# A change to a kernel

A Trainium2 kernel in raw Bass. Each change is traced through the code before it is run; then its result is given, and at the end why.

## The inputs

From the reference program:

~~~python
D_MODEL = 1024
BATCH = 1
SEQ = 256
DEPTH = 2
N_MIXERS = 4
EPS = 1e-6
Q_BLOCK = 128
CHUNK = 128
MLA_HEADS = 8
MLA_NOPE = 128
MLA_ROPE = 64
MLA_V = 128
MLA_Q_LORA = 384
MLA_KV_LORA = 256
ROPE_THETA = 10000.0
DIFF_HEADS = 8
DIFF_HD = D_MODEL // (2 * DIFF_HEADS)
MLSTM_HEADS = 8
MLSTM_QK = D_MODEL // 2 // MLSTM_HEADS
MLSTM_V = D_MODEL // MLSTM_HEADS
RET_HEADS = D_MODEL // 256
RET_QK = 256
RET_V = 2 * D_MODEL // RET_HEADS
FFN_HIDDEN = 2816
CONV_W = 3
DEPTH_2 = 1
ATT_HEADS = 8
ATT_HEAD_DIM = 128
ATT_WIDTH = ATT_HEADS * ATT_HEAD_DIM
MOBA_BLOCK = 256
MOBA_TOPK = 3
Q_CHUNK = 128
ROPE_THETA_2 = 500000.0
ROPE_DIM = ATT_HEAD_DIM // 4
GDN_HEADS = 8
GDN_KDIM = 128
GDN_VDIM = 128
GDN_KWIDTH = GDN_HEADS * GDN_KDIM
GDN_VWIDTH = GDN_HEADS * GDN_VDIM
CONV_WIDTH = 4
GDN_CHUNK = 64
NEG = -1e30
IN_COLS = int(sum(IN_SPLITS))
IN_OFFSETS = [int(o) for o in np.cumsum(IN_SPLITS)[:-1]]
_drawn_inputs = setup_inputs
def setup_inputs(seed=0):
    out = dict(first_inputs(seed))
    for name, value in second_inputs(seed + 1).items():
        if name != "x":
            out[name + "_2"] = value
    return out
def setup_inputs(seed=0):
    import zlib
    import numpy as np
    out = dict(_drawn_inputs(seed))
    spreads = {}
    factors = {'ffn_conv_b': 3.934, 'diff_subln_g': 4.383, 'gdn_norm_w_2': 3.041, 'post_norm_w_2': 2.798}
    for name, (base, spread) in spreads.items():
        noise = np.random.default_rng([zlib.crc32(name.encode()), seed]).standard_normal(out[name].shape)
        drawn = base * np.exp(spread * noise) if base else spread * noise
        out[name] = __import__('jax').numpy.asarray(drawn.astype(out[name].dtype))
    for name, factor in factors.items():
        out[name] = (out[name] * factor).astype(out[name].dtype)
    return out
~~~

## The kernel

This version passes the check below. Parts that the changes do not touch are left out, as marked.

~~~python
from contextlib import ExitStack
import math
import numpy as np
import concourse.bass as bass
from concourse import mybir
F32 = mybir.dt.float32
F32R = mybir.dt.float32r
ALU = mybir.AluOpType
ACT = mybir.ActivationFunctionType
AX = mybir.AxisListType
P = 128
TOK = 256
NT = TOK // P
D = 1024
KB = D // P
EPS = 1e-6
HEADS = 8
FFN = 2816
FFN_STEPS = FFN // (2 * P)
PAIRS = HEADS // 2
MLA_QL, MLA_KVL, MLA_ROPE, MLA_NOPE = 384, 256, 64, 128
MLA_QB, MLA_KVB = MLA_QL // P, MLA_KVL // P
MLA_SCALE = (MLA_NOPE + MLA_ROPE) ** -0.5
MLA_DOWN = MLA_QL + MLA_KVL + MLA_ROPE
# ... lines 25 to 29 left out
class Phase:
    def __init__(self, name, widths, count, gpsimd_low=(), lagging=(), lag=1):
        self.name, self.widths, self.count, self.gpsimd_low, self.lagging = name, widths, count, gpsimd_low, lagging
        self.lag = lag
        self.base = {}
def phases():
    every = {k: 1024 for k in range(6)}
    four = {k: 1024 for k in range(4)}
    ph = dict(
        down_a=Phase("down_a", {k: MLA_DOWN for k in range(6)}, 1),
        down_b=Phase("down_b", {k: MLA_DOWN for k in range(2)}, 1),
        mla=Phase("mla", {0: MLA_QB * 256, 1: MLA_KVB * 256, 2: 1024}, HEADS, lagging=(2,)),
        ffn0=Phase("ffn0", every, FFN_STEPS, (3,), (5,)),
        diff=Phase("diff", {k: 1024 for k in (2, 0, 1, 3)}, HEADS, (1, 3), (3,), 2),
        ffn1=Phase("ffn1", every, FFN_STEPS, (3,), (5,)),
        gates=Phase("gates", {4: KB * 16}, 1),
        gdn=Phase("gdn", {k: 1024 for k in range(3)}, HEADS, (0, 1, 2)),
# ... lines 47 to 52 stand in the diff
        for k in p.widths:
            p.base[k] = used[k]
            used[k] += p.count
# ... lines 56 to 62 stand in the diff
    VEC[name] = (sum(w for _, w in VEC.values()), width)
for _n, _w in (("q_gain", MLA_QB), ("kv_gain", MLA_KVB), ("sub_gain", 1),
               ("gdn_gain", 1), ("norm_scale", 8), ("power", 8), ("conv", HEADS * 12), ("ffn_conv", 2 * FFN_STEPS * 16),
# ... lines 66 to 101 left out
        both = np.concatenate([co, co], 1), np.concatenate([-si, si], 1)
# ... lines 103 to 113 left out
def lay_out(a):
# ... lines 115 to 144 left out
    def chunks(name, parts):
        for slot, x in parts.items():
            out[f"w_{name}_{slot}"] = np.ascontiguousarray(x).reshape(x.shape[0] * P, -1)
    down = np.concatenate([f["mla_w_dq"][0], f["mla_w_dkv"][0]], 1).reshape(KB, P, MLA_DOWN)
    chunks("down_a", {k: down[k:k + 1] for k in range(6)})
    chunks("down_b", {k: down[6 + k:7 + k] for k in range(2)})
    def rows(w):
        return w.reshape(-1, P, D)
# ... lines 153 to 158 left out
    for layer in range(2):
# ... lines 160 to 171 left out
    chunks("gdn", {n: heads(part(4 + n), P) for n in range(3)})
    chunks("gdnz", {3 + n: heads(part(7), P)[n::2] for n in range(2)})
    o = 8 * D
    chunks("gates", {4: w_in[:, o:o + 16].reshape(KB, P, 16).transpose(1, 0, 2)[None]})
# ... lines 176 to 182 stand in the diff
    ctx = ExitStack()
    scope = [ctx]
    def sb(name, shape, dt=F32):
        return scope[-1].enter_context(nc.sbuf_tensor(name, shape, dt))
# ... lines 187 to 190 left out
    def sem(name):
        return ctx.enter_context(nc.semaphore(name))
    def sems(prefix, names):
        return {n: sem(f"{prefix}_{n}") for n in names.split()}
    raw = [sb(f"raw{k}", [P, 1024]) for k in range(5)]
    high = [sb(f"high{k}", [P, 1024], F32R) for k in range(5)]
    low = [sb(f"low{k}", [P, 1024], F32R) for k in range(5)]
# ... lines 198 to 204 left out
    xh = sb("xh", [P, KB, TOK], F32R)
    xl = sb("xl", [P, KB, TOK], F32R)
# ... lines 207 to 215 left out
    acc = ctx.enter_context(nc.psum_tensor("acc", [P, 4, 512], F32))
    work = ctx.enter_context(nc.psum_tensor("work", [P, 4, 512], F32))
    W = [work[:, k, :] for k in range(4)]
# ... lines 219 to 221 left out
    def vcol(name, at=0, width=None):
# ... lines 223 to 233 left out
    high_done = [sem(f"high_done{k}") for k in range(6)]
    low_done = [sem(f"low_done{k}") for k in range(6)]
    used = [sem(f"used{k}") for k in range(6)]
    def load(sp, p, k, i):
        n, w = p.base[k] + i, p.widths[k]
        src = dram[f"w_{p.name}_{k}"]
        if not (isinstance(n, int) and n == 0):
            sp.wait_ge(low_done[k], n)
        at = slice(i * P, (i + 1) * P) if isinstance(i, int) else bass.ds(i * P, P)
        sp.dma_start(raw[k][:, 0:w], src[at, :]).then_inc(landed[k], 16)
# ... lines 244 to 249 left out
    def split_low(eng, is_gpsimd, p, k, i):
        n, w = p.base[k] + i, p.widths[k]
        if (k in p.gpsimd_low) != is_gpsimd:
            return
        eng.wait_ge(high_done[k], n + 1)
        eng.tensor_tensor(low[k][:, 0:w], raw[k][:, 0:w], high[k][:, 0:w], ALU.subtract).then_inc(low_done[k], 1)
    def refill(split, p, k, i):
        if not (isinstance(i, int) and i == p.count - 1):
            return split(p, k, i + 1)
        for q in p.after:
            if k in q.widths:
                return split(q, k, 0)
    def first_of_next(split, p):
        for q in p.after:
            for k in q.widths:
                if k not in p.widths:
                    split(q, k, 0)
    def hi_of(act):
        return lambda p, k, i: split_high(act, p, k, i)
    def lo_of(eng, is_gpsimd=False):
        return lambda p, k, i: split_low(eng, is_gpsimd, p, k, i)
    def chunk_ready(pe, p, k, i):
        pe.wait_ge(low_done[k], p.base[k] + i + 1)
# ... lines 273 to 280 left out
    def project_t(pe, out, k, width=P, offset=0, x=None, blocks=KB, arriving=None):
        x = x or (xh, xl)
        for b in range(blocks):
            if arriving is not None and b % 4 == 0:
                pe.wait_ge(n_["xl"], 4 * arriving + 2 + b // 2)
            o = b * width + offset
            last = mm3(pe, out, wslot(k, o, o + P), (x[0][:, b, :], x[1][:, b, :]), b == 0, b == blocks - 1)
        return last
    def rows_of_tile(pe, t, k, oh, ol, start, stop):
        for half in range(2):
            c = half * 512
            last = mm3(pe, acc[:, 2 * t + half, :], (oh[:, t * P:(t + 1) * P], ol[:, t * P:(t + 1) * P]),
                       wslot(k, c, c + 512), start, stop)
        return last
    def rows_out(pe, k, oh, ol, start, stop):
# ... lines 296 to 304 stand in the diff
        def __call__(self, ins):
            ins.then_inc(self.s, 1)
            self.k += 1
            assert self.k <= self.per
            self.eng.wait_ge(self.s, self.at + self.k)
    def over(eng, count, body, peel_end=1):
# ... lines 311 to 316 left out
    n_ = sems("n", "hid sq mean root hn turned xh xl gain")
    h = sems("h", "qkev s mx sm e p pt ptev vev pv oh ol rope roped turned turned_ev")
    DIFF_SEEN, ATT_SEEN = HEADS, 2 * HEADS
    q_ = sems("q", "acc sq mean root upd gain")
    def evac_split_act(act, items, banks, base, s, turned=None):
        for p, (src, gain, h, l, bank) in enumerate(items):
# ... lines 323 to 328 left out
        for p, (src, gain, h, l, bank) in enumerate(items):
            dve.wait_ge(s["xh"], base + p + 1)
            dve.scalar_tensor_tensor(l, src, gain, h, ALU.mult, ALU.subtract).then_inc(s["xl"], 1)
# ... lines 332 to 335 left out
    def spin(pe, bank, count):
        for _ in range(count):
            pe.matmul(bank, ident, cst("dist"), start=True, stop=True)
    def pre_pe(pe, n):
# ... lines 340 to 342 left out
        for t in range(NT):
            for half in range(2):
                pe.wait_ge(n_["hn"], 4 * n + 2 * t + half + 1)
                for b in range(4):
                    at = (4 * half + b) * P
# ... lines 348 to 351 left out
    def cols(half):
        return slice(512 * half, 512 * half + 512)
    def pre_square(act, n, t):
        for half in range(2):
# ... lines 356 to 363 left out
        for half in range(2):
# ... lines 365 to 378 left out
        for half in range(2):
# ... lines 380 to 393 left out
        for half in (0, 1):
# ... lines 395 to 403 left out
        for half in (1, 0):
# ... lines 405 to 430 left out
        for half in range(2):
            post_add(dve, n, 0, half)
        post_mean(dve, n, 1)
        for half in range(2):
# ... lines 435 to 449 left out
        for half in range(2):
# ... lines 451 to 489 left out
    oh, ol = sb("oh", [P, TOK], F32R), sb("ol", [P, TOK], F32R)
# ... lines 491 to 503 left out
        for src, bank, half in ((0, 0, 0), (1, 0, 1), (2, 1, 0), (3, 1, 1), (4, 2, 0), (5, 2, 1)):
# ... lines 505 to 517 left out
        split = hi_of(act)
# ... lines 519 to 540 left out
        split = lo_of(dve)
# ... lines 542 to 567 left out
    def mla_pe(pe):
# ... lines 569 to 588 left out
        def head(i):
            pe.wait_ge(h["qkev"], i + 1)
            pe.wait_ge(h["roped"], i + 1)
            first = isinstance(i, int) and i == 0
# ... lines 593 to 615 left out
            pe.wait_ge(h["vev"], i + 1)
# ... lines 617 to 621 left out
        head(0)
        head(1)
# ... lines 624 to 632 stand in the diff
            act.wait_ge(m["qk"], j + 1)
            act.activation(q_sb[:], W[0][:, 0:TOK], ACT.Copy)
            act.activation(k_sb[:], W[0][:, TOK:2 * TOK], ACT.Copy).then_inc(h["qkev"], 1)
        def head(i):
            first = isinstance(i, int) and i == 0
# ... lines 638 to 649 left out
            if more:
                refill(split, ph["mla"], 0, i + 1)
# ... lines 652 to 657 stand in the diff
        over(act, HEADS, head, 2)
    def mla_dve(dve):
        split = lo_of(dve)
        def rotate_queries(j):
            dve.wait_ge(used[1], ph["mla"].base[1] + j + 1)
            dve.tensor_tensor(qr_t[:], W[1][:, 0:TOK], cst("mla_rot"), ALU.mult).then_inc(h["roped"], 1)
        def take_values(j):
            if not (isinstance(j, int) and j == 0):
                dve.wait_ge(h["pv"], j)
            dve.tensor_copy(v_sb[:], W[1][:, TOK:2 * TOK].rearrange("p (t c) -> p t c", t=NT)).then_inc(h["vev"], 1)
        def head(i):
            first = isinstance(i, int) and i == 0
            more = not (isinstance(i, int) and i == HEADS - 1)
            chain = Chain(dve, h["sm"], 2, i)
# ... lines 672 to 684 stand in the diff
                rotate_queries(i + 1)
                take_values(i + 1)
            dve.wait_ge(h["oh"], i + 1)
            dve.tensor_tensor(ol[:], W[3][:, 0:TOK], oh[:], ALU.subtract).then_inc(h["ol"], 1)
# ... lines 689 to 691 left out
    f = [sems(f"f{j}", "g_mid v_mid g_tap v_tap gelu h32 hh hl") for j in range(2)]
# ... lines 693 to 696 left out
    hh = [sb(f"hh{j}", [P, TOK], F32R) for j in range(2)]
    hl = [sb(f"hl{j}", [P, TOK], F32R) for j in range(2)]
    def ffn_pe(pe, layer):
        p = (ph["ffn0"], ph["ffn1"])[layer]
        done = layer * FFN_STEPS
        def up(j, i):
            for gate, bank in ((1, 2 * j), (0, 2 * j + 1)):
                chunk_ready(pe, p, bank, i)
                if not (isinstance(i, int) and i + done == 0):
                    pe.wait_ge(f[j]["g_tap"] if gate else f[j]["v_tap"], 2 * (i + done))
                first = isinstance(i, int) and i == 0 and j == 0 and gate
                project_t(pe, W[bank][:, 0:TOK], bank, arriving=2 * layer + 1 if first else None).then_inc(used[bank], 1)
        def down(j, i, start=False, stop=False):
            chunk_ready(pe, p, 4 + j, i)
# ... lines 711 to 725 stand in the diff
    def ffn_act(act, layer):
        p = (ph["ffn0"], ph["ffn1"])[layer]
        done = layer * FFN_STEPS
        split = hi_of(act)
        def block(j, i, between):
            late = j == 1 and isinstance(i, int) and i == FFN_STEPS - 1
            for value in range(2):
                bank, s = 2 * j + value, f[j]
                act.wait_ge(used[bank], p.base[bank] + i + 1)
                if value and not (isinstance(i, int) and i + done == 0):
                    act.wait_ge(s["h32"], i + done)
                act.activation((cg, cv)[value][j][:], W[bank][:, 0:TOK], ACT.Identity,
                               scale=ffn_taps(layer, i, j, value, 1, 0),
                               bias=ffn_taps(layer, i, j, value, 3, 0)).then_inc((s["g_mid"], s["v_mid"])[value], 1)
                if not late:
# ... lines 741 to 746 stand in the diff
            act.activation(hh[j][:], h32[j][:], ACT.Copy).then_inc(f[j]["hh"], 1)
            if late:
                for bank in (2 * j, 2 * j + 1):
                    refill(split, p, bank, i)
# ... lines 751 to 760 stand in the diff
    def ffn_dve(dve, layer):
        p = (ph["ffn0"], ph["ffn1"])[layer]
        done = layer * FFN_STEPS
        split = lo_of(dve)
        def block(j, i):
            last_step = isinstance(i, int) and i == FFN_STEPS - 1
            for value in range(2):
                bank, s = 2 * j + value, f[j]
                mid, tap, c = (s["g_mid"], s["v_mid"])[value], (s["g_tap"], s["v_tap"])[value], (cg, cv)[value][j]
                dve.wait_ge(mid, i + done + 1)
                dve.scalar_tensor_tensor(c[:, 1:TOK], W[bank][:, 0:TOK - 1], ffn_taps(layer, i, j, value, 0, 0),
                                         c[:, 1:TOK], ALU.mult, ALU.add).then_inc(tap, 1)
                dve.wait_ge(tap, 2 * (i + done) + 1)
                dve.scalar_tensor_tensor(c[:, 0:TOK - 1], W[bank][:, 1:TOK], ffn_taps(layer, i, j, value, 2, 0),
                                         c[:, 0:TOK - 1], ALU.mult, ALU.add).then_inc(tap, 1)
                if not (j and last_step):
                    refill(split, p, bank, i)
# ... lines 778 to 787 stand in the diff
            refill(split, p, 4, i)
        over(dve, FFN_STEPS, step)
        refill(split, p, 5, FFN_STEPS - 1)
    def ffn_pool(pool, layer):
        p = (ph["ffn0"], ph["ffn1"])[layer]
        done = layer * FFN_STEPS
        split = lo_of(pool, True)
        def hidden(j, i):
            s = f[j]
            pool.wait_ge(s["gelu"], i + done + 1)
            pool.wait_ge(s["v_tap"], 2 * (i + done) + 2)
            if not (isinstance(i, int) and i + done == 0):
                pool.wait_ge(s["hh"], i + done)
            pool.tensor_tensor(h32[j][:], gelu[j][:], cv[j][:], ALU.mult).then_inc(s["h32"], 1)
            pool.wait_ge(s["hh"], i + done + 1)
            pool.tensor_tensor(hl[j][:], h32[j][:], hh[j][:], ALU.subtract).then_inc(s["hl"], 1)
# ... lines 804 to 839 left out
    def diff_pe(pe):
        def queries_keys(j, k):
            chunk_ready(pe, ph["diff"], k, j)
            first = isinstance(j, int) and j == 0 and k == 0
            project_t(pe, W[0][:, k * TOK:(k + 1) * TOK], k, arriving=2 if first else None).then_inc(used[k], 1)
        def values(j):
            chunk_ready(pe, ph["diff"], 2, j)
            if not (isinstance(j, int) and j == 0):
                pe.wait_ge(h["vev"], j + DIFF_SEEN)
            project_t(pe, W[1][:, 0:TOK], 2).then_inc(used[2], 1)
        def turn_values(j):
            pe.wait_ge(d["vtev"], j + 1)
            for t in range(NT):
                last = pe.transpose(W[1][:, t * P:(t + 1) * P], vt_sb[:, t * P:(t + 1) * P], ident)
            last.then_inc(d["vt"], 1)
# ... lines 855 to 858 left out
            last.then_inc(d["ot"], 1)
# ... lines 860 to 869 stand in the diff
            pe.wait_ge(h["qkev"], i + 1 + DIFF_SEEN)
            if not first:
                pe.wait_ge(h["ptev"], i + DIFF_SEEN)
            for j in range(2):
                for t in range(NT):
# ... lines 875 to 899 stand in the diff
            for t in range(NT):
# ... lines 901 to 906 left out
        values(0)
# ... lines 908 to 919 stand in the diff
            act.wait_ge(used[1], ph["diff"].base[1] + j + 1)
# ... lines 921 to 923 left out
        def take_values(j):
            act.wait_ge(used[2], ph["diff"].base[2] + j + 1)
            act.activation(vt_sb[:], W[1][:, 0:TOK], ACT.Copy).then_inc(d["vtev"], 1)
        def result_high(i):
            act.wait_ge(d["ot"], i + 1)
            act.activation(oh[:], W[3][:, 0:TOK], ACT.Copy, scale=sub[:]).then_inc(h["oh"], 1)
# ... lines 930 to 935 stand in the diff
                                      scale=DIFF_SCALE, accum_out=soft[:, 8 + k:9 + k])
# ... lines 937 to 954 stand in the diff
                last = act.activation(junk[:, t * P:(t + 1) * P], W[0][:, t * P:(t + 1) * P], ACT.Square,
# ... lines 956 to 958 left out
        refill(split, ph["diff"], 0, 0)
        take_qk(0)
        refill(split, ph["diff"], 1, 0)
# ... lines 962 to 967 stand in the diff
        dist = cst("dist")
        def take_values(j):
            dve.wait_ge(d["vt"], j + 1)
            if not (isinstance(j, int) and j == 0):
                dve.wait_ge(h["pv"], j + DIFF_SEEN)
            dve.tensor_copy(v_sb[:], W[1][:, 0:TOK].rearrange("p (t c) -> p t c", t=NT)).then_inc(h["vev"], 1)
# ... lines 974 to 982 left out
        def result_low(i):
            dve.wait_ge(h["oh"], i + 1 + DIFF_SEEN)
            dve.scalar_tensor_tensor(ol[:], W[3][:, 0:TOK], sub[:], oh[:], ALU.mult, ALU.subtract).then_inc(h["ol"], 1)
        def head(i):
            first = isinstance(i, int) and i == 0
# ... lines 988 to 990 left out
            chain = Chain(dve, h["sm"], 5, i, 2 * HEADS)
            dve.wait_ge(h["s"], i + 1 + DIFF_SEEN)
# ... lines 993 to 995 left out
            chain(last)
            if not first:
# ... lines 998 to 1003 stand in the diff
            for t in range(NT):
                last = dve.tensor_scalar(prob[:, t, :], prob[:, t, :], soft[:, 12 + t:13 + t], None, ALU.mult)
            chain(last)
            for t in range(NT):
                last = dve.scalar_tensor_tensor(prob[:, t, :], prob[:, 2 + t, :], soft[:, 14 + t:15 + t], prob[:, t, :],
                                                ALU.mult, ALU.add)
# ... lines 1010 to 1024 stand in the diff
            refill(split, ph["diff"], k, 0)
        take_values(0)
        refill(split, ph["diff"], 2, 0)
# ... lines 1028 to 1033 stand in the diff
        def result_root(i):
            pool.wait_ge(d["ms"], i + 1)
            pool.tensor_tensor(stat[:, 12:14], mean[:, 4:6], power[:, 0:2], ALU.pow).then_inc(d["root"], 1)
# ... lines 1037 to 1050 stand in the diff
        over(pool, HEADS, head, 2)
    close_scope()
# ... lines 1053 to 1058 left out
    obh, obl = sb("obh", [P, HEADS, TOK], F32R), sb("obl", [P, HEADS, TOK], F32R)
# ... lines 1060 to 1102 left out
        dve.scalar_tensor_tensor(gate["sp"][:], gate["z"][:], 0.0, gate["ln"][:], ALU.max, ALU.add).then_inc(z_["dve"], 1)
# ... lines 1104 to 1118 left out
    e_ = sems("e", "turned turned_v sums cums tv grown sq mean root tk back backev dd exp lu be kk mk mt mtev init_g bm init_v "
              "xm tt x t f1 f1ev f2 f2ev f3 f3ev f4 osq oss om oroot on ot o32 oh ol chain")
# ... lines 1121 to 1156 left out
        p, slot, c = source(x, e, j)
# ... lines 1158 to 1172 left out
        p, slot, c = source(x, e, j)
# ... lines 1174 to 1207 left out
    def is0(j):
        return isinstance(j, int) and j == 0
# ... lines 1210 to 1274 left out
        chain = Chain(dve, e_["sums"], 1, j)
# ... lines 1276 to 1278 left out
        chain = Chain(dve, e_["cums"], 1, j)
# ... lines 1280 to 1288 left out
        chain = Chain(dve, e_["chain"], 1, j)
# ... lines 1290 to 1311 left out
        chain = Chain(dve, e_["init_v"], 2, j)
# ... lines 1313 to 1323 left out
        last = pool.tensor_tensor(dec_l[:], dec_l[:], repeat(cst("strict_lower"), 4), ALU.mult)
# ... lines 1325 to 1372 left out
        more = not (isinstance(i, int) and i == PAIRS - 1)
# ... lines 1374 to 1451 left out
        split = hi_of(act)
        more = not (isinstance(i, int) and i == PAIRS - 1)
# ... lines 1454 to 1498 left out
        split = hi_of(act)
# ... lines 1500 to 1510 left out
        more = not (isinstance(i, int) and i == PAIRS - 1)
        split = lo_of(dve)
# ... lines 1513 to 1545 left out
        chain = Chain(dve, e_["oss"], 1, i)
# ... lines 1547 to 1579 left out
        split = lo_of(pool, True)
        more = not (isinstance(i, int) and i == PAIRS - 1)
# ... lines 1582 to 1606 left out
        pool.tensor_tensor(obl[:, pair, :], og32[:], obh[:, pair, :], ALU.subtract).then_inc(e_["ol"], 1)
    def gdn_pool(pool):
        split = lo_of(pool, True)
# ... lines 1610 to 1624 left out
    oah, oal = sb("oah", [P, HEADS, TOK], F32R), sb("oal", [P, HEADS, TOK], F32R)
# ... lines 1626 to 1691 left out
    def att_turn_prob(pe, i):
        pe.wait_ge(h["p"], i + 1 + ATT_SEEN)
        if isinstance(i, int) and i < 2:
            pe.wait_ge(t_["zs"], i + 1)
        for c in range(3):
            last = pe.transpose(W[3][:, c * P:(c + 1) * P], causal_prob[:, c * P:(c + 1) * P], ident)
        last.then_inc(h["pt"], 1)
# ... lines 1699 to 1718 left out
    def att_pe(pe):
        def head(i):
            more = not (isinstance(i, int) and i == HEADS - 1)
            att_scores(pe, i)
            if more:
# ... lines 1724 to 1733 stand in the diff
                att_turn(pe, i + 1)
# ... lines 1735 to 1739 left out
        pe.wait_ge(e_["o32"], PAIRS)
        att_turn(pe, 1)
        att_turn_values(pe, 1)
        head(1)
# ... lines 1744 to 1749 stand in the diff
    def att_take_turned(act, j):
        act.wait_ge(h["turned"], j + 1)
        act.activation(qk_col[:].rearrange("p a k -> p (a k)"), turn_bank(j), ACT.Copy).then_inc(h["turned_ev"], 1)
    def att_take_values(act, j):
        act.wait_ge(used[2], ph["att"].base[2] + j + 1)
        act.activation(vt_att[:], W[1][:, 0:TOK], ACT.Copy).then_inc(d["vtev"], 1)
    def att_gate_tanh(act, j):
        act.wait_ge(used[3], ph["att"].base[3] + j + 1)
# ... lines 1758 to 1772 left out
    def att_result_high(act, i):
        act.wait_ge(t_["o"], i + 1)
        at = slice(i, i + 1) if isinstance(i, int) else bass.ds(i, 1)
# ... lines 1776 to 1786 left out
    def att_act(act):
        split = hi_of(act)
        def head(i):
            more = not (isinstance(i, int) and i == HEADS - 1)
            if not more:
                first_of_next(split, ph["att"])
            att_exp(act, i)
            if more:
                att_take_qk(act, i + 1)
                refill(split, ph["att"], 0, i + 1)
            att_take_prob(act, i)
            if more:
                refill(split, ph["att"], 1, i + 1)
                att_take_turned(act, i + 1)
                att_take_values(act, i + 1)
                refill(split, ph["att"], 2, i + 1)
            att_result_high(act, i)
            if more:
                att_gate_tanh(act, i + 1)
                refill(split, ph["att"], 3, i + 1)
# ... lines 1807 to 1822 left out
        dve.tensor_copy(v_sb[:], W[1][:, 0:TOK].rearrange("p (t c) -> p t c", t=NT)).then_inc(h["vev"], 1)
# ... lines 1824 to 1826 left out
    def att_masked(dve, i):
        chain = Chain(dve, h["sm"], 3, i, 7 * HEADS)
        dve.wait_ge(h["s"], i + 1 + ATT_SEEN)
        chain(dve.tensor_tensor(causal_prob[:], W[2][:, 0:3 * P], cst("causal"), ALU.add))
        for t in range(NT):
            a, b = KEYS[t]
            last = dve.tensor_reduce(soft[:, t:t + 1], causal_prob[:, a:b], AX.X, ALU.max)
        chain(last)
        dve.tensor_scalar(soft[:, 4:6], soft[:, 0:2], -ATT_SCALE, None, ALU.mult).then_inc(h["mx"], 1)
        return chain
    def att_scaled(dve, i, chain):
        dve.wait_ge(h["e"], i + 1 + ATT_SEEN)
        chain(dve.reciprocal(soft[:, 12:14], soft[:, 8:10]))
        for t in range(NT):
            a, b = KEYS[t]
            last = dve.tensor_scalar(causal_prob[:, a:b], causal_prob[:, a:b], soft[:, 12 + t:13 + t], None, ALU.mult)
        last.then_inc(h["p"], 1)
    def att_gated(dve, i):
        dve.wait_ge(h["pv"], i + 1 + ATT_SEEN)
        dve.wait_ge(t_["zs"], i + 1)
        if not is0(i):
            dve.wait_ge(h["oh"], i + ATT_SEEN)
            dve.wait_ge(h["ol"], i + ATT_SEEN)
        dve.scalar_tensor_tensor(o32[:], W[2][:, 0:TOK], 0.5, zsilu[:], ALU.mult, ALU.mult).then_inc(t_["o"], 1)
    def att_dve(dve):
# ... lines 1852 to 1866 stand in the diff
                att_store_values(dve, i + 1)
# ... lines 1868 to 1874 left out
    def att_result_low(pool, i):
        pool.wait_ge(h["oh"], i + 1 + ATT_SEEN)
        at = slice(i, i + 1) if isinstance(i, int) else bass.ds(i, 1)
        pool.tensor_tensor(oal[:, at, :].rearrange("p a k -> p (a k)"), o32[:],
                           oah[:, at, :].rearrange("p a k -> p (a k)"), ALU.subtract).then_inc(h["ol"], 1)
    def att_pool(pool):
        split = lo_of(pool, True)
        def head(i):
            more = not (isinstance(i, int) and i == HEADS - 1)
            if more:
                for k in range(3):
                    refill(split, ph["att"], k, i + 1)
            else:
                first_of_next(split, ph["att"])
            att_result_low(pool, i)
            if more:
                refill(split, ph["att"], 3, i + 1)
# ... lines 1892 to 1896 left out
    r_ = dict(tha=f[0]["g_mid"], thb=f[0]["v_mid"], mh=f[0]["hh"], ma=f[0]["g_tap"], mb=f[0]["v_tap"],
              sum=f[1]["g_tap"], ml=f[1]["v_tap"])
    ACT_SEEN, DVE_SEEN = 2 * FFN_STEPS, 4 * FFN_STEPS
    tha, thb = sb("tha", [P, TOK]), sb("thb", [P, TOK])
# ... lines 1901 to 1936 stand in the diff
            for k, (s, th) in enumerate(((r_["tha"], tha), (r_["thb"], thb))):
                act.wait_ge(used[k], ph["out"].base[k] + i + 1)
                if not is0(i):
# ... lines 1940 to 1946 stand in the diff
            if not is0(i):
                act.wait_ge(used[4], ph["out"].base[4] + i)
            act.activation(mgh[:], mg[:], ACT.Copy, scale=0.5).then_inc(r_["mh"], 1)
            refill(split, ph["out"], 3, i)
        over(act, HEADS, group)
    def out_dve(dve):
        split = lo_of(dve)
# ... lines 1954 to 1960 stand in the diff
                dve.wait_ge(used[2 + k], ph["out"].base[2 + k] + i + 1)
                dve.scalar_tensor_tensor(out[:], th[:], 1.0, W[2 + k][:, 0:TOK], ALU.add, ALU.mult).then_inc(s, 1)
            dve.wait_ge(r_["mb"], i + 1 + DVE_SEEN)
            if not is0(i):
                dve.wait_ge(r_["mh"], i + ACT_SEEN)
            dve.tensor_tensor(mg[:], mga[:], mgb[:], ALU.add).then_inc(r_["sum"], 1)
            dve.wait_ge(r_["mh"], i + 1 + ACT_SEEN)
            dve.scalar_tensor_tensor(mgl[:], mg[:], 0.5, mgh[:], ALU.mult, ALU.subtract).then_inc(r_["ml"], 1)
            refill(split, ph["out"], 2, i)
            refill(split, ph["out"], 3, i)
        over(dve, HEADS, group)
    def out_pool(pool):
        split = lo_of(pool, True)
# ... lines 1974 to 1981 stand in the diff
    block = ctx.enter_context(nc.Block())
    @block.sync
    def _(sp):
# ... lines 1985 to 1995 left out
        def load_loop(p):
# ... lines 1997 to 2003 left out
            late = p.count == HEADS
# ... lines 2005 to 2015 left out
            if p.lag == 2:
                for k in p.lagging:
                    load(sp, p, k, p.count - 2)
# ... lines 2019 to 2025 stand in the diff
            for q in (p, pz):
# ... lines 2027 to 2067 left out
    def _(act):
# ... lines 2069 to 2073 left out
        for k in range(2, 6):
            split_high(act, ph["down_a"], k, 0)
# ... lines 2076 to 2082 stand in the diff
        boundary_act(act, 1, ph["ffn0"], 5)
        diff_setup_act(act)
# ... lines 2085 to 2095 left out
    def _(dve):
# ... lines 2097 to 2102 left out
        for k in range(2, 6):
            split_low(dve, False, ph["down_a"], k, 0)
        dve.wait_ge(g["const"], 32)
# ... lines 2106 to 2112 stand in the diff
        diff_setup_dve(dve)
        diff_dve(dve)
        boundary_dve(dve, 2, ph["diff"], 3)
# ... lines 2116 to 2124 left out
    def _(pool):
        start_pool(pool)
        pool.wait_ge(g["tables"], 32)
# ... lines 2128 to 2135 stand in the diff
        boundary_pool(pool, 2)
        refill(lo_of(pool, True), ph["diff"], 3, HEADS - 1)
# ... lines 2138 to 2157 left out
~~~

## The check

Each version is built for the chip and then run in the instruction-level simulator with its race detector on. The run must end, and the outputs must be finite and agree with the reference within bounds. A version can fail by a data race, a semaphore race, a deadlock, NaN or inf, wrong values, a read of memory that it has not written, or a refusal by the build. The simulator fills memory that was never written with NaN and refuses most reads of bytes that still belong to an earlier tile.

## Change 1, to the kernel above

~~~diff
--- before.py
+++ after.py
@@ -47,6 +47,7 @@
         gdnz=Phase("gdnz", {3: 1024, 4: 1024}, PAIRS, (3, 4)),
         att=Phase("att", four, HEADS, (0, 2, 3)),
         out=Phase("out", {k: 1024 for k in range(5)}, HEADS, (1, 3), (4,)),
+        out_last=Phase("out_last", {0: 1024}, 1),
     )
     used = dict.fromkeys(range(6), 0)
     for p in ph.values():
@@ -56,7 +57,8 @@
     ph["down_a"].after, ph["down_b"].after, ph["mla"].after = [ph["down_b"]], [ph["mla"]], [ph["ffn0"]]
     ph["ffn0"].after, ph["diff"].after, ph["ffn1"].after = [ph["diff"]], [ph["ffn1"]], [ph["gates"], ph["gdn"], ph["gdnz"]]
     ph["gates"].after, ph["gdn"].after, ph["gdnz"].after = [ph["gdnz"]], [ph["att"]], [ph["att"]]
-    ph["att"].after, ph["out"].after = [ph["out"]], []
+    ph["att"].after, ph["out"].after = [ph["out"]], [ph["out_last"]]
+    ph["out_last"].after = []
     return ph
 VEC = {}
 def _vec(name, width):
@@ -176,7 +178,8 @@
     o += 16
     chunks("out", {0: heads(w_in[:, o:o + D], P), 1: heads(w_in[:, o + D:o + 2 * D], P),
                    2: heads(f["w_branch_a_2"][0], P), 3: heads(f["w_branch_b_2"][0], P),
-                   4: rows(f["w_out_2"][0])})
+                   4: rows(f["w_out_2"][0])[:HEADS - 1]})
+    chunks("out_last", {0: rows(f["w_out_2"][0])[HEADS - 1:]})
     return out
 def build(nc, dram, y_out):
     ph = phases()
@@ -296,9 +299,23 @@
         for t in range(NT):
             last = rows_of_tile(pe, t, k, oh, ol, start, stop)
         return last
-    def rows_out_end(pe, k, oh, ol):
-        rows_of_tile(pe, 0, k, oh, ol, False, True).then_inc(q_["acc"], 1)
-        rows_of_tile(pe, 1, k, oh, ol, False, True).then_inc(used[k], 1)
+    def rows_out_end(pe, p, k, slot, oh, ol, high_ready, low_ready):
+        n = p.base[slot] + p.count
+        pe.wait_ge(high_done[slot], n)
+        pe.wait_ge(*high_ready)
+        for t in range(NT):
+            at = slice(t * P, (t + 1) * P)
+            for half in range(2):
+                pe.matmul(acc[:, 2 * t + half, :], oh[:, at], high[slot][:, cols(half)], start=False, stop=False)
+            if t == 0:
+                pe.wait_ge(low_done[slot], n)
+            for half in range(2):
+                pe.matmul(acc[:, 2 * t + half, :], oh[:, at], low[slot][:, cols(half)], start=False, stop=False)
+            if t == 0:
+                pe.wait_ge(*low_ready)
+            for half in range(2):
+                last = pe.matmul(acc[:, 2 * t + half, :], ol[:, at], high[slot][:, cols(half)], start=False, stop=True)
+            last.then_inc(q_["acc"] if t == 0 else used[k], 1)
     class Chain:
         def __init__(self, eng, s, per, i, seen=0):
             self.eng, self.s, self.per, self.at, self.k = eng, s, per, i * per + seen, 0
@@ -624,9 +641,7 @@
         with pe.Fori(2, HEADS - 1) as r:
             head(pe.snap(r))
         head(HEADS - 1)
-        chunk_ready(pe, ph["mla"], 2, HEADS - 1)
-        pe.wait_ge(h["ol"], HEADS)
-        rows_out_end(pe, 2, oh, ol)
+        rows_out_end(pe, ph["mla"], 2, 2, oh, ol, (h["oh"], HEADS), (h["ol"], HEADS))
     def mla_act(act):
         split = hi_of(act)
         def take_qk(j):
@@ -652,6 +667,8 @@
                 refill(split, ph["mla"], 1, i + 1)
             act.wait_ge(h["pv"], i + 1)
             act.activation(oh[:], W[3][:, 0:TOK], ACT.Copy).then_inc(h["oh"], 1)
+            if not more:
+                split(ph["ffn0"], 3, 0)
         take_qk(0)
         refill(split, ph["mla"], 0, 0)
         refill(split, ph["mla"], 1, 0)
@@ -672,13 +689,16 @@
             dve.wait_ge(h["s"], i + 1)
             chain(dve.tensor_reduce(soft[:, 0:2], W[2][:].rearrange("p (t k) -> p t k", t=NT), AX.X, ALU.max))
             dve.tensor_scalar(soft[:, 4:6], soft[:, 0:2], -MLA_SCALE, None, ALU.mult).then_inc(h["mx"], 1)
-            for k in range(2):
-                refill(split, ph["mla"], k, i)
+            refill(split, ph["mla"], 0, i)
+            if more:
+                refill(split, ph["mla"], 1, i)
             dve.wait_ge(h["e"], i + 1)
             chain(dve.reciprocal(soft[:, 12:14], soft[:, 8:10]))
             for t in range(NT):
                 last = dve.tensor_scalar(prob[:, t, :], prob[:, t, :], soft[:, 12 + t:13 + t], None, ALU.mult)
             last.then_inc(h["p"], 1)
+            if not more:
+                refill(split, ph["mla"], 1, i)
             if not first:
                 refill(split, ph["mla"], 2, i - 1)
             if more:
@@ -711,15 +731,17 @@
             pe.wait_ge(f[j]["hl"], i + done + 1)
             rows_out(pe, 4 + j, hh[j], hl[j], start, stop).then_inc(used[4 + j], 1)
         def step(i):
+            last_step = isinstance(i, int) and i == FFN_STEPS - 1
             up(0, i)
-            if not (isinstance(i, int) and i == 0):
+            if not (isinstance(i, int) and i == 0) and not last_step:
                 down(1, i - 1)
             up(1, i)
+            if last_step:
+                down(1, i - 1)
             down(0, i, start=isinstance(i, int) and i == 0)
         over(pe, FFN_STEPS, step)
-        chunk_ready(pe, p, 5, FFN_STEPS - 1)
-        pe.wait_ge(f[1]["hl"], FFN_STEPS + done)
-        rows_out_end(pe, 5, hh[1], hl[1])
+        seen = FFN_STEPS + done
+        rows_out_end(pe, p, 5, 5, hh[1], hl[1], (f[1]["hh"], seen), (f[1]["hl"], seen))
     def ffn_taps(layer, i, j, value, tap, lo_, hi_=None):
         at = layer * FFN_STEPS * 16 + (2 * j + value) * 4 + tap
         return vcol("ffn_conv", i * 16 + at, 1)
@@ -741,6 +763,8 @@
                     refill(split, p, bank, i)
             act.wait_ge(f[j]["g_tap"], 2 * (i + done) + 2)
             act.activation(gelu[j][:], cg[j][:], ACT.Gelu_apprx_tanh).then_inc(f[j]["gelu"], 1)
+            if late:
+                refill(split, p, 5, i - 1)
             act.wait_ge(f[j]["h32"], i + done + 1)
             if not (isinstance(i, int) and i + done == 0):
                 act.wait_ge(used[4 + j], used_before(i, j))
@@ -751,10 +775,16 @@
             between()
         def used_before(i, j):
             return p.base[4 + j] + i
+        def after_first(i):
+            if not isinstance(i, int):
+                refill(split, p, 5, i - 1)
+            elif i == 0 and layer == 0:
+                for k in (4, 5):
+                    split(p, k, 0)
         def step(i):
             if isinstance(i, int) and i == FFN_STEPS - 1:
                 first_of_next(split, p)
-            block(0, i, lambda: None if isinstance(i, int) and i == 0 else refill(split, p, 5, i - 1))
+            block(0, i, lambda: after_first(i))
             block(1, i, lambda: refill(split, p, 4, i))
         over(act, FFN_STEPS, step)
         refill(split, p, 5, FFN_STEPS - 1)
@@ -778,10 +808,14 @@
         def step(i):
             last_step = isinstance(i, int) and i == FFN_STEPS - 1
             block(0, i)
-            if not (isinstance(i, int) and i == 0):
+            if not isinstance(i, int):
                 refill(split, p, 5, i - 1)
+            elif i == 0 and layer == 0:
+                for k in (4, 5):
+                    split(p, k, 0)
             block(1, i)
             if last_step:
+                refill(split, p, 5, i - 1)
                 for bank in (2, 3):
                     refill(split, p, bank, i)
                 first_of_next(split, p)
@@ -860,10 +894,7 @@
         def add_output(i):
             chunk_ready(pe, ph["diff"], 3, i)
             pe.wait_ge(h["ol"], i + 1 + DIFF_SEEN)
-            if isinstance(i, int) and i == HEADS - 1:
-                rows_out_end(pe, 3, oh, ol)
-            else:
-                rows_out(pe, 3, oh, ol, isinstance(i, int) and i == 0, False).then_inc(used[3], 1)
+            rows_out(pe, 3, oh, ol, isinstance(i, int) and i == 0, False).then_inc(used[3], 1)
         def head(i):
             first = isinstance(i, int) and i == 0
             more = not (isinstance(i, int) and i == HEADS - 1)
@@ -875,25 +906,30 @@
                     last = pe.matmul(W[2 + j][:, t * TOK:(t + 1) * TOK], qz[j][:, t * P:(t + 1) * P], k_sb[:],
                                      start=True, stop=True)
             last.then_inc(h["s"], 1)
-            if more:
+            next_last = isinstance(i, int) and i == HEADS - 2
+            if more and not next_last:
                 values(i + 1)
+            if not more:
+                values(i)
+                add_output(i - 2)
             if not first:
                 turn_result(i - 1)
             if more:
                 for k in range(2):
                     queries_keys(i + 1, k)
             else:
-                pe.wait_ge(h["vev"], HEADS + DIFF_SEEN)
-                spin(pe, W[1][:], 5)
+                spin(pe, W[0][:], 1)
+                turn_values(i)
             pe.wait_ge(h["p"], i + 1 + DIFF_SEEN)
             for t in range(NT):
                 for b in range(NT):
                     last = pe.transpose(W[2][:, b * TOK + t * P:b * TOK + (t + 1) * P], prob[:, t, b * P:(b + 1) * P], ident)
             last.then_inc(h["pt"], 1)
-            if not first:
+            if not first and more and not next_last:
                 add_output(i - 1)
+            if more and not next_last:
+                turn_values(i + 1)
             if more:
-                turn_values(i + 1)
                 pe.wait_ge(h["qkev"], i + 2 + DIFF_SEEN)
             pe.wait_ge(h["ptev"], i + 1 + DIFF_SEEN)
             pe.wait_ge(h["vev"], i + 1 + DIFF_SEEN)
@@ -908,12 +944,13 @@
         turn_values(0)
         head(0)
         head(1)
-        with pe.Fori(2, HEADS - 1) as r:
+        with pe.Fori(2, HEADS - 2) as r:
             head(pe.snap(r))
+        head(HEADS - 2)
         head(HEADS - 1)
-        spin(pe, W[1][:], 4)
+        add_output(HEADS - 2)
         turn_result(HEADS - 1)
-        add_output(HEADS - 1)
+        rows_out_end(pe, ph["diff"], 3, 3, oh, ol, (h["oh"], HEADS + DIFF_SEEN), (h["ol"], HEADS + DIFF_SEEN))
     def diff_act(act):
         split = hi_of(act)
         def take_qk(j):
@@ -930,6 +967,8 @@
         def head(i):
             first = isinstance(i, int) and i == 0
             more = not (isinstance(i, int) and i == HEADS - 1)
+            if not more:
+                first_of_next(split, ph["diff"])
             act.wait_ge(h["mx"], i + 1 + DIFF_SEEN)
             for k in range(4):
                 last = act.activation(prob[:, k, :], prob[:, k, :], ACT.Exp, bias=soft[:, 4 + k:5 + k],
@@ -937,18 +976,23 @@
             last.then_inc(h["e"], 1)
             if not first:
                 result_high(i - 1)
-            if more:
+            next_last = isinstance(i, int) and i == HEADS - 2
+            if more and not next_last:
                 take_values(i + 1)
                 refill(split, ph["diff"], 2, i + 1)
+            if more:
                 refill(split, ph["diff"], 0, i + 1)
                 take_qk(i + 1)
+            else:
+                take_values(i)
+                refill(split, ph["diff"], 3, i - 2)
             act.wait_ge(h["pt"], i + 1 + DIFF_SEEN)
             act.activation(prob_t[:], W[2][:].rearrange("p (b q) -> p b q", b=NT), ACT.Copy).then_inc(h["ptev"], 1)
             if more:
                 refill(split, ph["diff"], 1, i + 1)
             else:
-                first_of_next(split, ph["diff"])
-            if not first:
+                refill(split, ph["diff"], 2, i)
+            if not first and more and not next_last:
                 refill(split, ph["diff"], 3, i - 1)
             act.wait_ge(h["pv"], i + 1 + DIFF_SEEN)
             for t in range(NT):
@@ -962,6 +1006,7 @@
         take_values(0)
         refill(split, ph["diff"], 2, 0)
         over(act, HEADS, head, 2)
+        refill(split, ph["diff"], 3, HEADS - 2)
         result_high(HEADS - 1)
     def diff_dve(dve):
         split = lo_of(dve)
@@ -998,6 +1043,8 @@
                 result_norm(i - 1)
             chain(dve.tensor_reduce(soft[:, 0:4], prob[:], AX.X, ALU.max))
             dve.tensor_scalar(soft[:, 4:8], soft[:, 0:4], -DIFF_SCALE, None, ALU.mult).then_inc(h["mx"], 1)
+            if not more:
+                split(ph["ffn1"], 4, 0)
             dve.wait_ge(h["e"], i + 1 + DIFF_SEEN)
             chain(dve.reciprocal(soft[:, 12:16], soft[:, 8:12]))
             chain(dve.tensor_scalar(soft[:, 14:16], soft[:, 14:16], lam[:, 5:6], None, ALU.mult))
@@ -1010,15 +1057,16 @@
             last.then_inc(h["p"], 1)
             if not first:
                 result_low(i - 1)
+            next_last = isinstance(i, int) and i == HEADS - 2
+            if not more:
+                take_values(i)
+                split(ph["ffn1"], 5, 0)
+            if more and not next_last:
+                refill(split, ph["diff"], 2, i + 1)
             if more:
-                refill(split, ph["diff"], 2, i + 1)
                 refill(split, ph["diff"], 0, i + 1)
                 refill(split, ph["diff"], 1, i + 1)
-            else:
-                first_of_next(split, ph["diff"])
-            if not first:
-                refill(split, ph["diff"], 3, i - 1)
-            if more:
+            if more and not next_last:
                 take_values(i + 1)
         dve.wait_ge(d["lam"], 5)
         for k in (0, 1):
@@ -1028,6 +1076,10 @@
         over(dve, HEADS, head, 2)
         result_mean(HEADS - 1)
         result_norm(HEADS - 1)
+        refill(split, ph["diff"], 2, HEADS - 1)
+        last_chunk = ph["diff"].base[3] + HEADS
+        dve.wait_ge(high_done[3], last_chunk)
+        dve.tensor_tensor(low[3][:], raw[3][:], high[3][:], ALU.subtract).then_inc(low_done[3], 1)
         result_low(HEADS - 1)
     def diff_pool(pool):
         split = lo_of(pool, True)
@@ -1037,14 +1089,15 @@
         def head(i):
             first = isinstance(i, int) and i == 0
             more = not (isinstance(i, int) and i == HEADS - 1)
+            next_last = isinstance(i, int) and i == HEADS - 2
             if not more:
-                first_of_next(split, ph["diff"])
+                refill(split, ph["diff"], 3, i - 2)
             if more:
                 refill(split, ph["diff"], 2, i + 1)
                 refill(split, ph["diff"], 0, i + 1)
                 refill(split, ph["diff"], 1, i + 1)
             result_root(i)
-            if not first:
+            if not first and more and not next_last:
                 refill(split, ph["diff"], 3, i - 1)
         for k in (0, 1, 2):
             refill(split, ph["diff"], k, 0)
@@ -1724,10 +1777,11 @@
                 for part in range(4):
                     att_queries_keys(pe, i + 1, part)
             else:
+                out_project(pe, 0, 0, xh, xl)
+            att_turn_prob(pe, i)
+            if not more:
                 pe.wait_ge(h["vev"], HEADS + ATT_SEEN)
-                for k in range(2):
-                    out_gate(pe, k)
-            att_turn_prob(pe, i)
+                out_project(pe, 1, 0, xh, xl)
             if more:
                 for part in range(2):
                     att_values(pe, i + 1, part)
@@ -1744,6 +1798,8 @@
         with pe.Fori(2, HEADS - 1) as r:
             head(pe.snap(r))
         head(HEADS - 1)
+        pe.wait_ge(e_["ol"], PAIRS)
+        out_project(pe, 3, 0, obh, obl)
     def att_take_qk(act, j):
         act.wait_ge(used[1], ph["att"].base[1] + j + 1)
         act.activation(qk_row[:].rearrange("p a k -> p (a k)"), W[0][:], ACT.Copy).then_inc(h["qkev"], 1)
@@ -1852,15 +1908,17 @@
         split = lo_of(dve)
         def head(i):
             more = not (isinstance(i, int) and i == HEADS - 1)
+            chain = att_masked(dve, i)
+            if not more:
+                refill(split, ph["att"], 2, i)
+            att_scaled(dve, i, chain)
             if not more:
                 first_of_next(split, ph["att"])
-            att_scaled(dve, i, att_masked(dve, i))
             if more:
                 att_rotate_rows(dve, i + 1)
                 refill(split, ph["att"], 1, i + 1)
                 if isinstance(i, int) and i == HEADS - 2:
                     refill(split, ph["att"], 0, i + 1)
-                    refill(split, ph["att"], 2, i + 1)
             att_gated(dve, i)
             if more:
                 att_gate_silu(dve, i + 1)
@@ -1901,36 +1959,37 @@
     mga, mgb = sb("mga", [P, TOK]), sb("mgb", [P, TOK])
     mg = sb("mg", [P, TOK])
     mgh, mgl = sb("mgh", [P, TOK], F32R), sb("mgl", [P, TOK], F32R)
-    def out_gate(pe, k):
-        chunk_ready(pe, ph["out"], k, 0)
-        project_t(pe, W[k][:, 0:TOK], k).then_inc(used[k], 1)
+    def out_project(pe, k, i, x_high, x_low):
+        chunk_ready(pe, ph["out"], k, i)
+        project_t(pe, W[k][:, 0:TOK], k, x=(x_high, x_low)).then_inc(used[k], 1)
     def out_pe(pe):
-        def add_output(i, start=False, stop=False):
+        def add_output(i):
             chunk_ready(pe, ph["out"], 4, i)
             pe.wait_ge(r_["ml"], i + 1 + DVE_SEEN)
-            if stop:
-                rows_out_end(pe, 4, mgh, mgl)
-            else:
-                rows_out(pe, 4, mgh, mgl, start, stop).then_inc(used[4], 1)
+            rows_out(pe, 4, mgh, mgl, isinstance(i, int) and i == 0, False).then_inc(used[4], 1)
         def group(i):
-            for k, x, freed in ((0, (xh, xl), (r_["tha"], ACT_SEEN)), (1, (xh, xl), (r_["thb"], ACT_SEEN)),
-                                (2, (oah, oal), (r_["ma"], DVE_SEEN)), (3, (obh, obl), (r_["mb"], DVE_SEEN))):
-                if is0(i) and k < 2:
-                    continue
-                chunk_ready(pe, ph["out"], k, i)
-                if not is0(i):
-                    pe.wait_ge(freed[0], i + freed[1])
-                project_t(pe, W[k][:, 0:TOK], k, x=x).then_inc(used[k], 1)
-                if k == 1 and not is0(i):
-                    add_output(i - 1, start=isinstance(i, int) and i == 1)
+            final = isinstance(i, int) and i == HEADS - 1
+            pe.wait_ge(r_["tha"], i + ACT_SEEN)
+            out_project(pe, 0, i, xh, xl)
+            pe.wait_ge(r_["thb"], i + ACT_SEEN)
+            out_project(pe, 1, i, xh, xl)
+            if not final:
+                add_output(i - 1)
+            pe.wait_ge(r_["ma"], i + DVE_SEEN)
+            out_project(pe, 2, i, oah, oal)
+            pe.wait_ge(r_["mb"], i + DVE_SEEN)
+            out_project(pe, 3, i, obh, obl)
+            if final:
+                add_output(i - 1)
         pe.wait_ge(h["ol"], HEADS + ATT_SEEN)
         pe.wait_ge(t_["zs"], HEADS)
-        pe.wait_ge(e_["ol"], PAIRS)
-        group(0)
+        out_project(pe, 2, 0, oah, oal)
         group(1)
-        with pe.Fori(2, HEADS) as r:
+        with pe.Fori(2, HEADS - 1) as r:
             group(pe.snap(r))
-        add_output(HEADS - 1, stop=True)
+        group(HEADS - 1)
+        ready = HEADS + DVE_SEEN
+        rows_out_end(pe, ph["out_last"], 4, 0, mgh, mgl, (r_["mh"], HEADS + ACT_SEEN), (r_["ml"], ready))
     def out_act(act):
         split = hi_of(act)
         def group(i):
@@ -1940,7 +1999,7 @@
                     act.wait_ge((r_["ma"], r_["mb"])[k], i + DVE_SEEN)
                 act.activation(th[:], W[k][:, 0:TOK], ACT.Tanh, scale=0.5).then_inc(s, 1)
                 refill(split, ph["out"], k, i)
-            if not is0(i):
+            if not is0(i) and not (isinstance(i, int) and i == HEADS - 1):
                 refill(split, ph["out"], 4, i - 1)
             refill(split, ph["out"], 2, i)
             act.wait_ge(r_["sum"], i + 1 + DVE_SEEN)
@@ -1954,7 +2013,7 @@
         def group(i):
             refill(split, ph["out"], 0, i)
             refill(split, ph["out"], 1, i)
-            if not is0(i):
+            if not is0(i) and not (isinstance(i, int) and i == HEADS - 1):
                 refill(split, ph["out"], 4, i - 1)
             for k, (s, th, out, ready) in enumerate(((r_["ma"], tha, mga, r_["tha"]), (r_["mb"], thb, mgb, r_["thb"]))):
                 dve.wait_ge(ready, i + 1 + ACT_SEEN)
@@ -1974,8 +2033,6 @@
         def group(i):
             refill(split, ph["out"], 0, i)
             refill(split, ph["out"], 1, i)
-            if not is0(i):
-                refill(split, ph["out"], 4, i - 1)
             refill(split, ph["out"], 2, i)
             refill(split, ph["out"], 3, i)
         over(pool, HEADS, group)
@@ -2019,7 +2076,8 @@
             if p.lagging and late:
                 load_next(p, True)
             for k in p.lagging:
-                load(sp, p, k, p.count - 1)
+                if p.name != "out":
+                    load(sp, p, k, p.count - 1)
             if p.lagging and not late:
                 load_next(p, True)
         def load_pairs(p, pz):
@@ -2076,7 +2134,6 @@
         down_act(act)
         mla_act(act)
         boundary_act(act, 0, ph["mla"], 2)
-        first_of_next(hi_of(act), ph["mla"])
         refill(hi_of(act), ph["mla"], 2, HEADS - 1)
         act.wait_ge(g["const"], 32)
         ffn_act(act, 0)
@@ -2106,7 +2163,6 @@
         down_dve(dve)
         mla_dve(dve)
         boundary_dve(dve, 0, ph["mla"], 2)
-        first_of_next(lo_of(dve), ph["mla"])
         refill(lo_of(dve), ph["mla"], 2, HEADS - 1)
         ffn_dve(dve, 0)
         boundary_dve(dve, 1, ph["ffn0"], 5)
@@ -2128,8 +2184,8 @@
         for t in range(NT):
             pre_pool(pool, 0, t)
         down_pool(pool)
+        split_low(pool, True, ph["ffn0"], 3, 0)
         boundary_pool(pool, 0)
-        first_of_next(lo_of(pool, True), ph["mla"])
         ffn_pool(pool, 0)
         boundary_pool(pool, 1)
         diff_pool(pool)
~~~

### Trace

1. Hunks in order.
- `phases`: new `out_last` (slot 0, one chunk), new `after` links.
- `lay_out`: `w_out_4` holds 7 row blocks, `w_out_last_0` one.
- `rows_out_end`: split waits on `high_done`, `low_done` and two readiness pairs; writes the four `acc` banks.
- mla PE, act, dve: new tail call; early `split(ffn0,3,0)`; slot 1 refill delayed at head 7.
- ffn PE, act, dve: last step runs `up(1)` before `down(1)`; slots 4 and 5 split later in layer 0; slot 5 refill moved.
- diff PE, act, dve, pool: heads 6 and 7 rearranged (`values`, `turn_values`, `add_output`, spin to `W[0]`); the last slot 3 low moves to DVE.
- att PE, dve: `out_project` for 0, 1 and 3 inside att; slot 2 and slot 4 splits moved.
- out PE, act, dve, pool: group 7 order, final chunk in slot 0.
- sync: no load of `out` slot 4 chunk 7. Main blocks: ffn0 first splits removed, pool slot 3 split added.

2. `rows_out_end`: does any operand get read before it is ready? `n = p.base[slot] + p.count`; `high_done[slot]` and `high_ready` precede oh×high, `low_done` precedes oh×low, `low_ready` precedes ol×high. For t=1 all waits are already passed. Each half has its own bank, with `start=False` throughout, so accumulation continues. Increments remain `q_["acc"]` once and `used[k]` once. `cols` is a sibling closure that exists before the call. Closed.

3. mla tail: slot 3 high is now made by act after `oh` at head 7, its low by pool before `boundary_pool(0)`. Pool waits on `high_done[3]` in `split_low`; act reaches that split without printed dependence on pool, since mla has no `gpsimd_low`. DVE's `refill(1,7)` waits on act's head 6 `refill(1,7)`. Slots 4 and 5 for ffn0 now come in `ffn_act` and `ffn_dve` at i=0 after `block(0,0)`. PE's first need is `down(0,0)`, after `up(1,0)`. Act's `block(0,0)` needs DVE taps and pool's `h32`, all of which precede the splits. Each slot has one producer per chunk. Closed.

4. ffn last step, i=10: PE does up(0,10), up(1,10), down(1,9), down(0,10). Does act stall? Its `block(1,10)` reads banks 2 and 3, waits `h32` 10+done, gelu after `g_tap`, then `refill(5,9)`. That makes high(5,10); if it waits on `used[5]`, down(1,9) sits right after up(1,10) and needs only `hl` 10 and chunk (5,9), split in the runtime trip i=9. Writing `hh[1]` waits `used[5]` at base+10, the same event. DVE does `refill(5,9)` after `block(1,10)`, so its taps already exist for gelu. Load (5,10) needs low(5,9), made at i=9, so the following loads are not held. The body of `over` is left out; a first trip of 0, runtime middle trips and an integer last trip give chunks 1 to 9 and then 10. Closed.

5. diff, counted by hand. Head 5 issues values(6), add_output(4), turn_values(6). Head 6 skips values(7), add_output(5), turn_values(7). Head 7 issues values(7), add_output(5), turn_result(6), spin, turn_values(7). After the head come add_output(6), turn_result(7), the tail. Every index appears once.

6. `W[1]`: values(7) waits `vev` 7+8=15, DVE's copy of head 6's values, so the overwrite is ordered. `vt_sb`: act's take_values(7) waits `used[2]`, signalled after turn_values(6) in PE order; the Trainium skill states MATMULs start and complete in program order. `v_sb`: DVE waits `pv` 15, then `vev` 16 gates PV(7). Closed.

7. `spin(pe, W[0][:], 1)`: does it overwrite PV(6) while act's Square still reads it? It sits after turn_result(6), where queries_keys sat in earlier heads. `result_root` waits `d["ms"]`, the norm and the transposed result follow, so the squares lie upstream of turn_result. The exact wait is in left-out lines. `qkev` 16 covers act's take of q and k. PV(7) follows on the same engine. Closed as far as printed.

8. `oh`, `ol`, `W[3]`: result_high(6) waits `ot` 7, from turn_result(6), issued after add_output(5). add_output(5) waits `ol` 14, so result_low(5) has read `W[3]` before turn_result(6) overwrites it. For head 7, turn_result(7) follows add_output(6). Closed.

9. Slot 3 chain: pool head 7 `refill(3,5)` makes low chunk 6 from act's `refill(3,i-2)`; load (3,7) waits that low; act's `refill(3,6)` makes high 7; DVE waits `high_done[3]` at base+8 and subtracts. Two engines increment `low_done[3]`: could the order flip? The load between them waits for pool's increment, so DVE's comes after. The DVE low write cannot precede the data it needs. Act waits nothing DVE issues later: result_norm(7) precedes DVE's wait. Pool then takes ffn1 slot 3 alone. Slots 4 and 5 for ffn1: act first in head 7, DVE after `mx` and after `take_values(7)`. take_values(7) needs turn_values(7), which needs act's take after result_high(6); turn_result(6) needs result_norm(6), issued by DVE before `mx`. No cycle.

10. att head 7: out_project(0,0) writes `W[0]` before the `vev` wait. Reader: act's att_take_qk(7), issued before att_take_turned(7), whose `qk_col` the scores of head 7 consume. att_scores is left out, but that data flow already orders act's read. `W[1]` still waits `vev` 24. out_project(3,0) precedes the `t_["zs"]` wait, but att_turn_prob(7) has already written `W[3]` after `p` 24, and DVE issues silu(7) in head 6, before att_scaled(7). PV follows the prob evacuation. `e_["ol"]` precedes the `obh` read. Slot 2 low waits act's head 6 refill; slot 4 follows att_scaled. Closed.

11. out: add_output runs for 0 to 6, so `used[4]` reaches base+7; act's `mgh` at i=7 waits base+7, supplied by add_output(6) at the end of group 7. The tail raises it to base+8. Slot 4 rows 0:896 suffice for chunks 0 to 6. Chunk (0) of `out_last`: DVE's and act's `refill(0,7)` reach it via `after`, pool skips; `load_next(p, True)` loads it, waiting low chunk 7 from DVE group 6. Its body is left out; slot 0 is non-lagging as in other phases. DVE blocks at `refill(0,7)` only until act's tanh(7), which waits `ma` 7 from group 6. `mh` and `ml` targets include ACT_SEEN and DVE_SEEN.

12. No fault was reached. The riskiest new access is DVE writing `low[3]` for the last diff chunk, closed by `dve.wait_ge(high_done[3], last_chunk)` together with the load's wait on `low_done`. Residual doubt lies in left-out waits of turn_result, att_scores and the loader. The forecast is a pass.

Verdict before the run: it passes the check (chance of passing: 77 in 100).

### Result

The version failed with a data race.

~~~text
PsumBankConflict: PSUM bank conflict (core 0): PE WRITE(work) and the earlier DVE READ(work) both use PSUM bank 7, partitions 0-31, and nothing orders them: the earlier instruction is DVE instruction #429 and engine PE is only synchronized with DVE instructions through #428.
Prior Instruction I-6628 : DVE TensorScalarPtr wait:S[h_oh]>=14 out=[dt.float32r@ol_set:[[256, 128], [1, 256]]] in=[dt.float32@work_set+1536:[[2048, 128], [1, 256]], dt.float32@sub_set:[[1, 128], [1, 1]], dt.float32r@oh_set:[[256, 128], [1, 256]]] op0=AluOpType.mult reverse0=False op1=AluOpType.subtract reverse1=False apply_transpose=False is_tensor_scalar_addr=False is_scalar_tensor_tensor=True is_tensor_tensor_scan=False negate_second_output=False  update:S[h_ol]++1
Current Instruction I-1887 :  PE Matmult out=[dt.float32@work_set+1536:[[2048, 128], [1, 256]]] in=[dt.float32@k_sb_set:[[256, 128], [1, 256]], dt.float32@qz1_set:[[256, 128], [1, 128]]] start_tensor_calc=True stop_tensor_calc=True tile_size=(128, 128) tile_position=(0, 0) 
~~~

## Trying a fix

The message pairs a PE score matmul into `W[3]` (`work` +1536, `qz1`, bank 7) with an earlier DVE read waiting `h_oh` >= 14. As i + 1 + 8 = 14, that read is `result_low(5)`, issued in DVE head 6 after `h["p"]` reaches 15. PE head 6 waits for that `p`, but for nothing later from DVE; its old `add_output(5)` waited `h["ol"]` 14. The condition `not first and more and not next_last` moved it into head 7, behind that head's scores, so those scores overwrite `W[3]` unordered. Step 8 guarded only `turn_result(6)`. The repair must supply `ol` 14 before the head 7 scores. Waiting there keeps the moved `add_output(5)` in place. `turn_result(7)` already follows `add_output(6)`, which waits 15; the other moved outputs keep their bank guards in printed lines.

~~~diff
--- before.py
+++ after.py
@@ -902,4 +902,6 @@
             if not first:
                 pe.wait_ge(h["ptev"], i + DIFF_SEEN)
+            if not more:
+                pe.wait_ge(h["ol"], i - 1 + DIFF_SEEN)
             for j in range(2):
                 for t in range(NT):
~~~

In head 7 the new target is 7 - 1 + 8 = 14, exactly `result_low(5)`. That step waits `oh` 14, which follows `turn_result(5)` in PE head 6, so no cycle arises. `result_low(6)` needs `turn_result(6)`, later on PE, so the count cannot run past 14 early. The act read of `W[3]` is covered through `oh`. The remaining risk is a second fault hidden in the later diff tail, att or out changes, whose left-out waits cannot be checked. Chance of passing: 80 in 100.

The patched version passed the check.

The run confirms that the wait for `ol` 14 cures the race, though the patched version was not run on a chip. It gives up only the chance for head 7's scores to start before `result_low(5)` ends; the moved `add_output(5)` and the rest of the change stay. The added line waits for the reader itself and no later count. The claim in the try that the other moved outputs keep their bank guards in printed lines goes too far for the spin into `W[0]`: as step 7 says, its exact wait is in left-out lines, so there the printed lines alone do not decide.

## Why change 1 failed

The Trainium skill's PSUM page says that two engines on one bank and quadrant at once raise `PSUM_COLLISION` and corrupt data, so a write has to be ordered after the other engine's last read. Before the change the order came from `add_output(5)`, which head 6 issued after its transposes of `prob`. A read that came late would also fetch new scores. On hardware the values can be wrong if the two overlap in time.

The trace in hindsight. Step 8 went wrong. It said "add_output(5) waits `ol` 14, so result_low(5) has read `W[3]` before turn_result(6) overwrites it". That holds, but it took `turn_result(6)` for the next writer of `W[3]`. Head 7 first runs `pe.matmul(W[2 + j][:, t * TOK:(t + 1) * TOK], ...)`, and the printed order of `head` puts this loop above `add_output(i - 2)`. The try says that step 8 guarded only `turn_result(6)`; the step also placed `turn_result(7)` after `add_output(6)`, which holds, and the writer that it missed is the score loop.

Step 5 listed the moved calls of heads 5 to 7 but left the scores out of the list. With them in it, `add_output(5)` and its `pe.wait_ge(h["ol"], i + 1 + DIFF_SEEN)` are seen to cross them. In heads 2 to 6 that wait, met in the head before, still protects the scores: head 5 runs `add_output(4)`, which waits 13.

Step 12 placed the residual doubt in the left-out waits of `turn_result`, `att_scores` and the loader, while the deciding lines were printed in `diff_pe`.

To carry over. When a change moves a call later on an engine's queue, list every access that the call's waits used to precede. Check that each is still ordered, directly or through other waits, after the conflicting accesses of the other engines, and in PSUM count every access to the same bank and quadrant as conflicting. Do not check only the access nearest the new position.
